# A change to a kernel

A Trainium2 kernel in raw Bass. Each change is traced through the code before it is run; then its result is given, and at the end why.

## The inputs

From the reference program:

~~~python
D_MODEL = 1024
BATCH = 1
SEQ = 512
DEPTH = 1
GRID_W = 64
CTX_LEN = 256
GLA_HEADS = 4
GLA_DK = 64
GLA_DV = 128
GLA_KEY = GLA_HEADS * GLA_DK
GLA_VAL = GLA_HEADS * GLA_DV
GLA_RANK = 16
GLA_CHUNK = 64
GATE_NORMALIZER = 16.0
POOL_WINDOWS = (2, 4, 8, 16)
POOL_GROUPS = 4
POOL_CH = 128
POOL_WIDTH = POOL_GROUPS * POOL_CH
N_BRANCHES = 2
N_EXPERTS = 16
D_EXPERT = 1024
EC_CAPACITY = 2
EPS = 1e-6
CTX_COLS = (GLA_KEY, GLA_VAL, GLA_RANK, GLA_RANK)
N_CTX_COLS = GLA_KEY + GLA_VAL + 2 * GLA_RANK
ALL_COLS = (N_CTX_COLS, GLA_KEY, GLA_VAL, POOL_WIDTH, N_BRANCHES * D_MODEL)
D_IN = N_CTX_COLS + GLA_KEY + GLA_VAL + POOL_WIDTH + N_BRANCHES * D_MODEL
DEPTH_2 = 2
HEAD_DIM = 64
ROPE_THETA = 10000.0
NORM_EPS = 1e-6
QUERY_BLOCK = 128
N_MEM = 256
SWA_HEADS = 8
SWA_KV_HEADS = 2
SWA_WINDOW = 128
NSA_HEADS = 8
NSA_KV_GROUPS = 2
NSA_CMP_BLOCK = 32
NSA_CMP_STRIDE = 16
NSA_SEL_BLOCK = 64
NSA_N_SEL = 16
NSA_WINDOW = 512
NSA_FORCE_BONUS = 1e4
MLA_HEADS = 8
N_BRANCH = 3
def setup_inputs(seed=0):
    out = dict(first_inputs(seed))
    for name, value in second_inputs(seed + 1).items():
        if name != "x":
            out[name + "_2"] = value
    return out
def setup_inputs(seed=0):
    import zlib
    import numpy as np
    out = dict(_drawn_inputs(seed))
    spreads = {}
    factors = {'ctx': 2.72,
     'c_ctx': 3.761,
     'norm1_g': 6.382,
     'norm2_g': 7.023,
     'b_decay': 6.935,
     'gla_norm_g': 8.0,
     'swa_sinks_2': 5.187,
     'nsa_pe_k_2': 8.0,
     'nsa_pe_v_2': 2.712,
     'mla_q_norm_2': 4.65,
     'mla_kv_norm_2': 2.802,
     'norm_xattn_2': 3.425}
    for name, (base, spread) in spreads.items():
        noise = np.random.default_rng([zlib.crc32(name.encode()), seed]).standard_normal(out[name].shape)
        drawn = base * np.exp(spread * noise) if base else spread * noise
        out[name] = jnp.asarray(drawn.astype(out[name].dtype))
    for name, factor in factors.items():
        out[name] = (out[name] * factor).astype(out[name].dtype)
    return out
~~~

## The kernel

This version passes the check below. Parts that the changes do not touch are left out, as marked.

~~~python
from contextlib import ExitStack
import concourse.bass as bass
from concourse import mybir
import numpy as np
F32 = mybir.dt.float32
I32 = mybir.dt.int32
U32 = mybir.dt.uint32
ALU = mybir.AluOpType
ACT = mybir.ActivationFunctionType
AX = mybir.AxisListType
P = 128
T, D, CTX, MEM = 512, 1024, 256, 256
KD, TT = D // P, T // P
# ... lines 14 to 16 left out
E, CAP, FE = 16, 2 * T // 16, 1024
LAYERS = 2
HEADS, HD = 8, 64
NCMP = (T - 32) // 16 + 1
# ... lines 21 to 34 left out
SLOTS = SLOTS_ONE + E * SLOTS_EXPERT + LAYERS * SLOTS_LAYER
def numbered(stages):
    first, n = {}, 0
    for name, count in stages:
        first[name] = n
# ... lines 40 to 48 stand in the diff
    ("kcvc", 2), ("b_fm", 12), ("cmp", 4), ("ot1", 4), ("merge1", 16),
    ("kr", 2), ("lat", 5), ("rms_q", 1), ("rms_kv", 1), ("q_fm", 16), ("k_fm", 8), ("v_mla", 4),
    ("ot2", 4), ("merge2", 16), ("out", 8),
    ("rms_x", 1), ("rms_m", 1), ("xq", 4), ("xk", 4), ("xv", 2), ("ot3", 4), ("xo", 8),
    ("rms_f", 1), ("gu", 2 * NFF), ("down", 8)])
BANKS = 3
BANK0 = 5
# ... lines 56 to 77 left out
def constants():
    c = np.zeros((P, N_CST), np.float32)
    r = np.arange(P)
    def put(arr, at, name, v):
        o, w = at[name]
        arr[:, o:o + w] = v
# ... lines 84 to 124 left out
def two_blocks(nc, stream, xT_d, ctxT_d, memT_d, pos_d, cst_d, cs1_d, cse_d, inv_d, pr1_d, pr2_d, out_d):
    ctx = ExitStack()
    with ctx:
        def sb(name, shape, dt=F32):
            return ctx.enter_context(nc.sbuf_tensor(name, shape, dt))
        def sem(name):
            return ctx.enter_context(nc.semaphore(name))
# ... lines 132 to 136 left out
        sq = sb("sq", [P, 2, T])
        rstd = sb("rstd", [P, 2, T])
        sig = sb("sig", [P, 2, T])
# ... lines 140 to 146 stand in the diff
            a = arena[:, where[0]:where[0] + n]
            where[0] += n
            assert where[0] <= ARENA, where[0]
            return a.rearrange(dims, **sizes) if dims else a
        pr1 = carve(N_PR1)
        mods = carve(96, "p (n c) -> p n c", c=2)
# ... lines 153 to 158 stand in the diff
        kall = kq[:, 0:1536].rearrange("p (m t) -> p m t", m=2)
        qx = kq[:, 1536:2560].rearrange("p (m t) -> p m t", m=2)
# ... lines 161 to 166 left out
        oT = arena[:, where[0] - 3072:where[0] - 1024].rearrange("p (m t) -> p m t", m=4)
        qm = carve(2048, "p (d t) -> p d t", d=4)
        km = carve(2048, "p (d t) -> p d t", d=4)
# ... lines 170 to 175 stand in the diff
        pa = [poolreg[:, 1280 + 1920 * b:1280 + 1920 * (b + 1)] for b in range(2)]
        posi = y[:, 7, :].bitcast(I32)
        yflat = y[:, :, :].rearrange("p k t -> p (k t)")
        inv = yflat[:, 0:2048].rearrange("p (g t) -> p g t", g=4)
        pT = yflat[:, 2048:4096].rearrange("p (g t) -> p g t", g=4)
        kdT = yflat[:, 0:3072].rearrange("p (m d c) -> p m d c", m=6, d=4)
# ... lines 182 to 199 stand in the diff
        pr2 = carve(N_PR2)
        Q = carve(4096, "p (m t) -> p m t", m=8)
        K = carve(4096, "p (m t) -> p m t", m=8)
        V = carve(2048)
        vtok = V[:, 0:TT * 408].rearrange("p (m n) -> p m n", m=TT)
        vmla = V.rearrange("p (m n) -> p m n", m=TT)
# ... lines 206 to 215 left out
        vcmp = carve(P)
# ... lines 217 to 222 left out
        def c_(name):
            o, w = CST[name]
            return cst[:, o:o + w]
        def p1(name, i=None):
            o, w = PR1[name]
            return pr1[:, o:o + w] if i is None else pr1[:, o + i:o + i + 1]
# ... lines 229 to 231 left out
        def ce_(name):
            o, w = CSE[name]
            return cse[:, o:o + w]
# ... lines 235 to 239 left out
        loaded_pos = sem("loaded_pos")
        loaded_pr2 = sem("loaded_pr2")
# ... lines 242 to 248 stand in the diff
        ctx_made = sem("ctx_made")
        gates_made = sem("gates_made")
# ... lines 251 to 261 left out
        o_squared = sem("o_squared")
        rstd_o = sem("rstd_o")
# ... lines 264 to 272 stand in the diff
        scored, biased, exped, cmp_masked = sem("scored"), sem("biased"), sem("exped"), sem("cmp_masked")
# ... lines 274 to 286 left out
            def bank(self, n):
                return bank[:, BANK0 + n % BANKS, :]
            def wait_made(self, eng, n):
                eng.wait_ge(self.made_sem, self.base + n + 1)
            def wait_taken(self, eng, n):
                eng.wait_ge(self.taken_sem, self.base + n + 1)
        def units():
            out = []
            for qt in range(TT):
                for hh in range(HEADS):
                    g, t = hh // 4, hh % 4
                    r = slice(64 * g, 64 * g + 64)
# ... lines 299 to 305 stand in the diff
                    for hh in range(HEADS):
                        g, t = hh // 4, hh % 4
                        r = slice(64 * g, 64 * g + 64)
                        u = dict(sec=1, qt=qt, h=hh, scale=HD ** -0.5, sink=None, gate=(qt, 3 * hh + branch),
# ... lines 310 to 333 stand in the diff
                u["nb"] = -(-u["nk"] // P)
# ... lines 335 to 343 left out
        def _(sp):
# ... lines 345 to 354 left out
        def _(pe):
            class Weights:
                def __init__(self, slots_before):
                    self.rot0, self.pos, self.seen, self.back = slots_before, 0, 0, 0
                def tile(self, n=1):
                    s = self.pos // SLOT
                    assert (self.pos + n - 1) // SLOT == s
                    if s == self.seen:
                        pe.wait_ge(landed[s % RING], self.rot0 * 16 + 16 * (s // RING + 1))
                        self.seen += 1
                    a = ring[:, s % RING, (self.pos % SLOT) * P:(self.pos % SLOT + n) * P]
                    self.pos += n
                    return a
# ... lines 368 to 371 left out
                def finish(self, tiles, slots):
# ... lines 373 to 379 left out
                    if n:
                        pe.drain().then_inc(slot_read, n)
            W = [None]
            N = [None]
            def mm(out, lhsT, rhs, start, stop, loose=False, hold=False):
                ins = pe.matmul(out, lhsT, rhs, start=start, stop=stop, skip_group_check=loose)
                return ins
            def release():
                n = W[0].pending()
                if n:
                    pe.drain().then_inc(slot_read, n)
            def begin(n):
                if n >= BANKS:
                    N[0].wait_taken(pe, n - BANKS)
                return N[0].bank(n)
# ... lines 395 to 408 left out
            def rms_sum(n, sq0, nk, width=T):
                b = begin(n)
                for k in range(nk):
                    pe.wait_ge(squared, sq0 + k + 1)
                    ins = mm(b[:, 0:width], c_("ones"), sq[:, k % 2, 0:width], k == 0, k == nk - 1)
                    ins.then_inc(summed, 1)
                pe.drain().then_inc(N[0].made_sem, 1)
            W[0] = Weights(0)
# ... lines 417 to 429 stand in the diff
            ch = lambda k: hc[:, k, :]
# ... lines 431 to 433 left out
            def gemm2(n):
                ws = [W[0].tile() for _ in range(KD)]
                for i, (src, w) in enumerate(((xh, T), (ch, CTX))):
# ... lines 437 to 439 left out
                    ins.then_inc(made1, 1)
# ... lines 441 to 451 left out
            for g in range(4):
                b = begin(n1("poolw", g))
                pe.wait_ge(pooled, g + 1)
                mm(b, pr1[:, pwo + P * g:pwo + P * (g + 1)], pT[:, g, :], True, True).then_inc(made1, 1)
            wuo = PR1["wup"][0]
            N[0].wait_taken(pe, n1("r", 1))
            for d in range(4):
                for i, (o, w) in enumerate(((CTX, T), (0, CTX))):
                    b = begin(n1("zk", 4 * d + i))
                    mm(b[:, 0:w], pr1[:, wuo + P * d:wuo + P * (d + 1)], rbuf[:, o:o + w], True, True
                       ).then_inc(made1, 1)
                pe.wait_ge(kd_made, d + 1)
                for i, (a, b_) in enumerate(((0, 4), (4, 6))):
# ... lines 465 to 467 left out
                    ins.then_inc(made1, 1)
            N[0].wait_taken(pe, n1("zk", 15))
            for i in range(11):
                for dr in range(2):
# ... lines 472 to 477 left out
                    ins.then_inc(made1, 1)
# ... lines 479 to 496 left out
            for u in range(17):
                if u < 16:
# ... lines 499 to 505 left out
                    ins.then_inc(made1, 1)
                if u >= 1:
                    intra(u - 1)
            for hh in range(4):
                b = begin(n1("rms_o", hh))
                pe.wait_ge(o_squared, hh + 1)
                mm(b, c_("ones"), osq[:, hh, :], True, True).then_inc(made1, 1)
# ... lines 513 to 527 left out
            for m in range(TT):
                for half in range(2):
# ... lines 530 to 532 left out
                    ins.then_inc(made1, 1)
# ... lines 534 to 539 left out
            ins.then_inc(made1, 1)
            b = begin(n1("affT"))
            pe.wait_ge(aff_made, 1)
            for m in range(TT):
                ins = pe.transpose(b[0:E, P * m:P * m + P], aff[:, 2, m, :], c_("ident"))
            ins.then_inc(made1, 1)
            b = begin(n1("slotT"))
            pe.wait_ge(slot_made, 1)
# ... lines 548 to 593 stand in the diff
                    ins = mm(b, yexp[:, p, P * t:P * t + P], selw[:, p, :], p == 0, p == 7)
                ins.then_inc(made1, 1)
            rms_sum(n1("rms_f"), 3 * KD, KD)
            with pe.Fori(0, LAYERS) as l:
                W[0] = Weights(l * (SLOTS_LAYER // RING) + (SLOTS_ONE + E * SLOTS_EXPERT) // RING)
# ... lines 599 to 602 left out
                def rope(name, n_tiles, rhs, nk, perm, raw, m=P):
                    for i, (what, j) in enumerate(rope_order(n_tiles)):
                        if what == "raw":
                            gemm(no(name, i), rhs, nk)
                        else:
                            b = begin(no(name, i))
                            N[0].wait_taken(pe, no(name, rope_order(n_tiles).index(("raw", j))))
                            mm(b[0:m, :], c_(perm)[0:m, 0:m], raw(j)[0:m], True, True).then_inc(made2, 1)
                def attend(sec):
                    us = SECTION[sec]
                    first = us[0]["n"]
                    for s in range(len(us) + 3):
                        if s < len(us):
# ... lines 616 to 619 left out
                            mm(bank[:, n % 2, 0:u["nk"]], u["q"], u["k"], True, True).then_inc(scored, 1)
# ... lines 621 to 633 left out
                        if 2 <= s <= len(us) + 1:
                            u = us[s - 2]
                            n = u["n"]
                            pe.wait_ge(turned_out, ub + n + 1)
                            if s - 2 >= 2:
# ... lines 639 to 645 stand in the diff
                            qt = us[s - 3]["qt"]
                            n = no(f"ot{sec}", qt)
                            if qt >= 2:
                                N[0].wait_taken(pe, n - 2)
                            b = bank[:, 6 + qt % 2, :]
                            pe.wait_ge(tok_done, l * 16 + 4 * sec + qt + 1)
# ... lines 652 to 678 left out
                mm(b[:, 0:NCMP], p2("w2k"), cmp1[:, 0, 0:NCMP], True, True).then_inc(made2, 1)
                b = begin(no("cmp", 3))
                mm(b[0:NCMP, 0:P], cmp1[:, 1, 0:NCMP], p2("w2v"), True, True).then_inc(made2, 1)
# ... lines 682 to 687 left out
                mm(b, c_("permM"), lat[:, 5, :], True, True).then_inc(made2, 1)
# ... lines 689 to 727 left out
            for k in range(KD):
                pe.wait_ge(squared, SQ_ONE + LAYERS * SQ_LAYER + k + 1)
                mm(b, c_("ones"), sq[:, k % 2, :], k == 0, k == KD - 1).then_inc(summed, 1)
            pe.drain().then_inc(made1, 1)
        @block.scalar
        def _(act):
# ... lines 734 to 741 left out
            def squares(src, nk, base, width=T, ready=None):
                for k in range(nk):
# ... lines 744 to 748 left out
                    act.activation(sq[:, k % 2, 0:width], src(k), ACT.Square).then_inc(squared, 1)
            def inv_root(N, n, slot_, features, width=T):
                N.wait_made(act, n)
                act.activation(rstd[:, slot_, 0:width], N.bank(n)[:, 0:width], ACT.Ln, bias=c_("eps"),
                               scale=1.0 / features).then_inc(N.taken_sem, 1)
                act.drain()
                act.activation(rstd[:, slot_, 0:width], rstd[:, slot_, 0:width], ACT.Exp, scale=-0.5
# ... lines 756 to 765 stand in the diff
            for g in range(4):
                N.wait_made(act, n1("g", g))
                act.activation(gT[:, g, :], N.bank(n1("g", g)), ACT.Silu).then_inc(taken1, 1)
            for d in range(4):
                act.wait_ge(la_in, d + 1)
                act.activation(las[:, 1, :], las[:, 0, :], ACT.Abs)
                act.drain()
                act.activation(las[:, 1, :], las[:, 1, :], ACT.Exp, scale=-1.0)
                act.drain()
# ... lines 775 to 789 left out
            for hh in range(4):
# ... lines 791 to 794 left out
                act.activation(rstd[:, hh % 2, :], N.bank(n), ACT.Ln, bias=c_("eps"), scale=1.0 / DV
                               ).then_inc(taken1, 1)
                act.drain()
# ... lines 798 to 809 left out
            squares(lambda k: x[:, k, :], KD, 2 * KD, ready=lambda k: N.wait_taken(act, n1("out", k)))
# ... lines 811 to 819 stand in the diff
                act.wait_ge(ang_made, i + 1)
                act.activation(c_t, s_, ACT.Sin, scale=0.5)
                act.activation(s_, s_, ACT.Sin).then_inc(sin_made, 1)
            with act.Fori(0, LAYERS) as l:
# ... lines 824 to 827 left out
                def attend(sec):
                    us = SECTION[sec]
                    for s in range(len(us) + 3):
# ... lines 831 to 842 left out
                        if 1 <= s <= len(us):
# ... lines 844 to 849 left out
                            act.activation(probsT[0:w, n % 2, 0:P * u["nb"]], bank[0:w, 2 + n % 2, 0:P * u["nb"]],
                                           ACT.Copy).then_inc(turned_out, 1)
                        if s >= 3 and us[s - 3]["last"]:
                            qt = us[s - 3]["qt"]
# ... lines 854 to 859 left out
                act.dma_start(pr2, pr2_d[bass.ds(l, 1)].rearrange("a p n -> p (a n)")).then_inc(loaded_pr2, 16)
# ... lines 861 to 863 left out
                act.activation(sgate, vtok[:, :, 384:408], ACT.Sigmoid).then_inc(sgate_made, 1)
# ... lines 865 to 867 left out
                for i in range(2):
# ... lines 869 to 871 left out
                    act.drain().then_inc(cmp_silu, 1)
# ... lines 873 to 898 left out
            act.wait_ge(made1, N_ONE + 1)
            act.activation(rstd[:, 0, :], bank[:, BANK0, :], ACT.Ln, bias=c_("eps"), scale=1.0 / D)
            act.drain()
# ... lines 902 to 904 left out
                act.dma_start(out_d[:, k, :], h[:, k, :]).then_inc(out_sem, 16)
# ... lines 906 to 911 stand in the diff
            for g, w in enumerate(WINDOWS):
                pool.wait_ge(pool_in, g + 1)
                u = pu[g].rearrange("p (r c) -> p r c", r=ROWS)
                src, at, lo = u, 0, 0
                s = 1
                lo, hi = 0, 80
                while s < w:
# ... lines 919 to 922 left out
                    pool.drain()
                    src, at, s = dst, 1 - at, 2 * s
                base = [pa[i].rearrange("p (r c) -> p r c", c=80)[:, :, 0:64] for i in range(2)]
                if at == 1:
                    keep = pa[1][:, 0:640].rearrange("p (r c) -> p r c", r=ROWS)
                    pool.tensor_copy(keep[:, :, 8:72], src[:, :, 8:72])
                    pool.drain()
                    src = keep
                pool.memset(pa[0], 0.0)
                pool.drain()
                pool.tensor_copy(base[0][:, 8:16, :], src[:, :, 8:72])
                pool.drain()
                src, at, s, lo, hi = base[0], 1, 1, 0, 24
                while s < w:
# ... lines 937 to 940 left out
                    pool.drain()
                    src, at, s = dst, 1 - at, 2 * s
                out = pT[:, g, :].rearrange("p (r c) -> p r c", r=ROWS)
                pool.tensor_tensor(out, src[:, 8:16, :], inv[:, g, :].rearrange("p (r c) -> p r c", r=ROWS), ALU.mult)
                pool.drain()
                pool.tensor_tensor(out, out, u[:, :, 8:72], ALU.subtract).then_inc(pooled, 1)
        @block.vector
        def _(dve):
            dr = dve.drain
            N = Numbers(ONE, made1, taken1, 0)
            n1 = N.no
            def take(N, n, out, src=None, m=P, width=512):
                N.wait_made(dve, n)
                dve.tensor_copy(out, N.bank(n)[0:m, 0:width] if src is None else src).then_inc(N.taken_sem, 1)
            def norm(src, dst, gain, slot_, nk, width=T, shift=None, inc=None):
# ... lines 956 to 960 left out
                if shift is not None:
                    dr()
                    for k in range(nk):
                        ins = dve.tensor_scalar(dst(k), dst(k), shift(k), None, ALU.add)
                        if inc is not None:
# ... lines 966 to 975 stand in the diff
                                         op0=ALU.add, op1=ALU.mult)
# ... lines 977 to 984 left out
            for g in range(4):
# ... lines 986 to 988 left out
                dve.tensor_copy(pu[g].rearrange("p (r c) -> p r c", r=ROWS)[:, :, 8:72],
                                N.bank(n1("pool", g)).rearrange("p (r c) -> p r c", r=ROWS)).then_inc(taken1, 1)
# ... lines 991 to 996 left out
            for j in range(2):
                N.wait_made(dve, n1("q", j))
                dve.tensor_scalar(qx[:, j, :], N.bank(n1("q", j)), DKH ** -0.5, None, ALU.mult).then_inc(taken1, 1)
# ... lines 1000 to 1002 left out
            for g in range(4):
                N.wait_made(dve, n1("poolw", g))
                dve.tensor_scalar(mixT[:, g, :], N.bank(n1("poolw", g)), p1("pool_scale", g), None, ALU.mult
                                  ).then_inc(taken1, 1)
            for d in range(4):
                if d >= 1:
                    dve.wait_ge(expo_out, d)
                for i, (o, w) in enumerate(((CTX, T), (0, CTX))):
                    n = n1("zk", 4 * d + i)
                    N.wait_made(dve, n)
                    dve.tensor_scalar(las[:, 0, o:o + w], N.bank(n)[:, 0:w], p1("b_decay", d), None, ALU.add
                                      ).then_inc(taken1, 1)
# ... lines 1015 to 1066 left out
            for u in range(16):
# ... lines 1068 to 1076 left out
                dr().then_inc(taken1, 1)
# ... lines 1078 to 1083 left out
            def merge(N, name, t, i, first, gate_no):
# ... lines 1085 to 1089 left out
                half = sig[:, (i // 2) % 2, :]
                if first:
                    dve.tensor_tensor(y[:, t, :], half, N.bank(n), ALU.mult).then_inc(N.taken_sem, 2)
                else:
                    dve.tensor_tensor(tmp[:, :], half, N.bank(n), ALU.mult)
                    dr()
                    dve.tensor_tensor(y[:, t, :], y[:, t, :], tmp[:, :], ALU.add).then_inc(N.taken_sem, 2)
# ... lines 1097 to 1099 left out
            for t in range(8):
                n = n1("out", t)
                N.wait_made(dve, n)
                dve.scalar_tensor_tensor(out=x[:, t, :], in0=N.bank(n), scalar=mods[:, 16 + t, 0:1], in1=x[:, t, :],
                                         op0=ALU.mult, op1=ALU.add).then_inc(taken1, 1)
# ... lines 1105 to 1115 left out
            dve.tensor_tensor(aff[:, 0, :, :], lg, stat[:, 0, :].rearrange("p (m o) -> p m o", o=1)
                              .to_broadcast([P, TT, E]), ALU.subtract).then_inc(taken1, 1)
# ... lines 1118 to 1123 left out
            dve.tensor_tensor(aff[:, 2, :, :], aff[:, 1, :, :], stat[:, 1, :].rearrange("p (m o) -> p m o", o=1)
                              .to_broadcast([P, TT, E]), ALU.mult).then_inc(aff_made, 1)
            N.wait_made(dve, n1("affT"))
            dve.tensor_copy(work, N.bank(n1("affT"))[0:E, :])
# ... lines 1128 to 1138 left out
            dve.tensor_tensor_scan(slot, work, mark, 0.0, ALU.mult, ALU.add)
            dr()
# ... lines 1141 to 1179 stand in the diff
                dr()
                dve.tensor_scalar(tmp[:, :], N.bank(a), ce_("cidx"), None, ALU.is_equal).then_inc(taken1, 1)
                dr()
                dve.tensor_tensor(selw[:, p, :], tmp[:, :], N.bank(b), ALU.mult).then_inc(taken1, 1)
            for t in range(8):
                n = n1("scatter", t)
                N.wait_made(dve, n)
                dve.scalar_tensor_tensor(out=x[:, t, :], in0=N.bank(n), scalar=mods[:, 40 + t, 0:1], in1=x[:, t, :],
                                         op0=ALU.mult, op1=ALU.add).then_inc(taken1, 1)
# ... lines 1189 to 1217 left out
            with dve.Fori(0, LAYERS) as l:
# ... lines 1219 to 1222 left out
                def rope(name, n_tiles, raw, out, cos_, sin_):
                    order = rope_order(n_tiles)
                    for i, (what, j) in enumerate(order):
# ... lines 1226 to 1232 left out
                        else:
                            dve.tensor_tensor(rope2, N.bank(n), sin_, ALU.mult)
                            dr()
                            dve.tensor_tensor(out(j), rope1[:, j % 2, :], rope2, ALU.add).then_inc(taken2, 1)
                def attend(sec):
                    us = SECTION[sec]
                    for s in range(len(us) + 2):
                        if s < len(us):
                            u = us[s]
                            n, nk, c8 = u["n"], u["nk"], slice(u["n"] % 8, u["n"] % 8 + 1)
# ... lines 1243 to 1245 left out
                                dve.tensor_tensor(S[:, nk - P:nk], S[:, nk - P:nk], c_("causal"), ALU.add)
# ... lines 1247 to 1262 left out
                            if u["kind"] == "cmp":
                                dve.wait_ge(exped, ub + n + 1)
                                dve.scalar_tensor_tensor(out=probs[:, n % 3, 0:nk], in0=probs[:, n % 3, 0:nk], scalar=1.0,
                                                         in1=c_("cmp_mul")[:, o:o + NCMP], op0=ALU.mult, op1=ALU.mult)
                                dr().then_inc(cmp_masked, 1)
                                dve.tensor_reduce(den[:, c8], probs[:, n % 3, 0:nk], AX.X, ALU.add)
# ... lines 1269 to 1275 stand in the diff
                                dve.tensor_tensor(den[:, c8], den[:, c8], esink[:, c8], ALU.add)
                                dr()
                            if u["kind"] == "cmp":
# ... lines 1279 to 1282 left out
                            if u["first"] and u["h"] == 0 and u["qt"] >= 2:
                                N.wait_made(dve, no(f"ot{sec}", u["qt"] - 2))
# ... lines 1285 to 1316 left out
                def blocks(i, name):
                    src = K[:, 2 + i, :]
                    win = bass.AP(tensor=src.tensor, offset=src.offset, ap=[list(src.ap[0]), [1, 32], [16, NCMP]])
                    dve.tensor_tensor(cmpb, win, p2(name).rearrange("p (j o) -> p j o", o=1)
                                      .to_broadcast([P, 32, NCMP]), ALU.add).then_inc(blocks_made, 1)
# ... lines 1322 to 1338 left out
                dve.tensor_tensor(lat[:, 5, :], rope1[:, 0, :], rope2, ALU.add).then_inc(taken2, 1)
# ... lines 1340 to 1355 left out
                def residual(name):
                    for t in range(8):
                        n = no(name, t)
                        N.wait_made(dve, n)
                        dve.tensor_tensor(x[:, t, :], N.bank(n), x[:, t, :], ALU.add).then_inc(taken2, 1)
# ... lines 1361 to 1387 left out
def weight_stream(w):
    stream = np.zeros((SLOTS, P, SLOT * P), np.float32)
    at = [0]
    def put(block, tiles=1):
        s, c = divmod(at[0], SLOT)
        stream[s, 0:block.shape[0], c * P:c * P + block.shape[1]] = block
        at[0] += tiles
    def fm(m, c0, k=KD, width=P):
        for i in range(k):
            put(m[P * i:P * i + P, c0:c0 + width])
    def columns_of(m, parts):
        return np.concatenate([m[:, a:b] for a, b in parts], axis=1)
    def quads(m, k):
        for i in range(k):
            put(m[P * i:P * i + P], 4)
# ... lines 1403 to 1410 stand in the diff
    fm(win, P)
    r = np.zeros((D, P), np.float32)
    r[:, 0:16], r[:, 32:48] = win[:, 768:784], win[:, 784:800]
    fm(r, 0)
# ... lines 1415 to 1419 left out
    for t in range(8):
        fm(win, 2080 + P * t)
        fm(w["w_gla_proj"][0], P * t, 4)
        fm(win, 3104 + P * t)
        fm(w["w_pool_proj"][0], P * t, 4)
    for t in range(8):
# ... lines 1426 to 1438 stand in the diff
        win = w["w_in_2"][l]
        def head_pairs(c0):
            for t in range(4):
                fm(columns_of(win, [(c0 + 64 * t, c0 + 64 * t + 64), (c0 + 64 * t + 256, c0 + 64 * t + 320)]), 0)
# ... lines 1443 to 1466 left out
        for hh in range(HEADS):
            fm(w["mla_w_q_b_2"][l], MLA_D * hh, 3, MLA_D)
        for hh in range(HEADS):
# ... lines 1470 to 1492 left out
def small_weights(w):
    p1 = np.zeros((P, N_PR1), np.float32)
    def put(arr, at, name, v):
        o, n = at[name]
        arr[:, o:o + n] = v
# ... lines 1498 to 1520 left out
def kernel(**inputs):
# ... lines 1522 to 1525 left out
    p1, p2 = small_weights(w)
# ... lines 1527 to 1540 left out
~~~

## The check

Each version is built for the chip and then run in the instruction-level simulator with its race detector on. The run must end, and the outputs must be finite and agree with the reference within bounds. A version can fail by a data race, a semaphore race, a deadlock, NaN or inf, wrong values, a read of memory that it has not written, or a refusal by the build. The simulator fills memory that was never written with NaN and refuses most reads of bytes that still belong to an earlier tile. The race detector takes semaphore waits and drains, with what follows from them, as order. Queue order serves between TensorE's matmuls and transposes, except in the row-tile case below; on another engine it does not order a compute instruction's write after an earlier compute instruction's read, whatever the distance. It also counts as data races, when nothing orders them, two engines on one PSUM bank and 32-partition quadrant, reads included; two matmuls from different row tiles of one tiling mode into one bank and quadrant; and two Pool instructions in which different Q7 cores both read or both write the same 16 partitions, the cores being counted from each operand's start partition. A wait on an engine's compute instruction covers its earlier compute instructions. Most reads of SBUF or PSUM bytes last written under another tensor's name are refused, padding included.

## Change 1, to the kernel above

~~~diff
--- before.py
+++ after.py
@@ -40,9 +40,9 @@
         n += count
     return first, n
 ONE, N_ONE = numbered([
-    ("ada", 1), ("rms_x", 1), ("rms_c", 1), ("pool", 4), ("k", 4), ("r", 2), ("q", 2), ("v", 6), ("g", 4),
+    ("ada", 3), ("adaT", 3), ("rms_x", 1), ("rms_c", 1), ("pool", 4), ("k", 4), ("r", 2), ("q", 2), ("v", 6), ("g", 4),
     ("poolw", 4), ("zk", 16), ("kv", 22), ("s", 16), ("rms_o", 4), ("merge", 32), ("out", 8),
-    ("rms_2", 1), ("h2k", 8), ("logits", 1), ("affT", 1), ("slotT", 1), ("selw", 16), ("scatter", 8),
+    ("rms_2", 1), ("h2k", 8), ("logits", 1), ("affT", 1), ("slotT", 1), ("gather", 16), ("selw", 16), ("scatter", 8),
     ("rms_f", 1)])
 LAY, N_LAY = numbered([
     ("rms_mix", 1), ("a_fm", 10), ("v", 4), ("ot0", 4), ("merge0", 16),
@@ -140,7 +140,7 @@
         tmp = sb("tmp", [P, T])
         y = sb("y", [P, KD, T])
         bank = ctx.enter_context(nc.psum_tensor("bank", [P, 8, 512], F32))
-        ARENA = 28000
+        ARENA = 28096
         arena = sb("arena", [P, ARENA])
         where = [0]
         def carve(n, dims=None, **sizes):
@@ -153,6 +153,7 @@
         amp = carve(24, "p (s n) -> p s n", s=3)
         moe_from = where[0]
         cs1 = carve(N_CS1)
+        c2 = carve(KD * 32, "p (k c) -> p k c", k=KD)
         hc = carve(2048, "p (k t) -> p k t", k=KD)
         qe = hc.rearrange("p k t -> p (k t)").rearrange("p (d t) -> p d t", d=4)
         kq = carve(2560)
@@ -170,6 +171,7 @@
         decay = carve(48, "p (d c) -> p d c", d=4)
         gT = carve(2048, "p (m t) -> p m t", m=4)
         mixT = carve(2048, "p (m t) -> p m t", m=4)
+        adar = arena[:, where[0] - 2048:where[0] - 512].rearrange("p (i n) -> p i n", i=3)
         poolreg = carve(6144)
         SS = poolreg.rearrange("p (d c e) -> p d c e", d=4, c=12)
         pu = [poolreg[:, 640 * (g % 2):640 * (g % 2) + 640] for g in range(4)]
@@ -182,18 +184,19 @@
         where[0] = moe_from
         cse = carve(N_CSE)
         h2k = carve(4096, "p (m n) -> p m n", m=TT)
-        xsT = carve(512, "p (k c) -> p k c", k=8)
-        aT = carve(512, "p (k c) -> p k c", k=8)
-        sg = carve(512)
-        selx = carve(TT * CAP, "p (m c) -> p m c", m=TT)
-        yexp = carve(8 * D, "p (e n) -> p e n", e=8)
-        selw = carve(8 * T, "p (e t) -> p e t", e=8)
+        xs_all = carve(8 * D, "p (e k c) -> p e k c", e=8, k=KD)
+        yexp = xs_all.rearrange("p e k c -> p e (k c)")
+        xsT = carve(D, "p (k c) -> p k c", k=KD)
+        sg = carve(2 * 512, "p (b n) -> p b n", b=2)
+        acts = carve(FE)
+        aT = carve(FE, "p (k c) -> p k c", k=8)
+        selx = carve(TT * E * CAP, "p (m e c) -> p m e c", m=TT, e=E)
+        selw = arena[:, where[0] - 8 * T:where[0]].rearrange("p (e t) -> p e t", e=8)
         rows = carve(4 * T, "p (a t) -> p a t", a=4)
         affT, work, slot, mark = [rows[0:E, i, :] for i in range(4)]
         aff = carve(3 * TT * E, "p (a m e) -> p a m e", a=3, m=TT)
         stat = carve(2 * TT, "p (a m) -> p a m", a=2)
-        slot_tok = carve(TT * 18, "p (m e) -> p m e", m=TT)
-        slot_col = carve(TT)
+        slot_tok = carve(TT * E, "p (m e) -> p m e", m=TT)
         top8 = carve(8)[0:E, :]
         where[0] = 0
         cosT, sinT, cosM, sinM = [carve(T) for _ in range(4)]
@@ -242,7 +245,7 @@
         loaded_mem = sem("loaded_mem")
         made1, taken1 = sem("made1"), sem("taken1")
         made2, taken2 = sem("made2"), sem("taken2")
-        c2_ready = sem("c2_ready")
+        c2_zero, c2_ready = sem("c2_zero"), sem("c2_ready")
         squared, summed = sem("squared"), sem("summed")
         rstd_made = sem("rstd_made")
         h_made = sem("h_made")
@@ -264,9 +267,10 @@
         o_made = sem("o_made")
         affx, affe = sem("affx"), sem("affe")
         aff_made, slot_made = sem("aff_made"), sem("slot_made")
-        sel_ready, xs_made, xs_taken = sem("sel_ready"), sem("xs_made"), sem("xs_taken")
+        sel_ready, xs_taken = sem("sel_ready"), sem("xs_taken")
         gate_made, up_made, silu_made = sem("gate_made"), sem("up_made"), sem("silu_made")
         a_ready, y_made, y_taken = sem("a_ready"), sem("y_made"), sem("y_taken")
+        a_turned, aT_ready = sem("a_turned"), sem("aT_ready")
         x_made = sem("x_made")
         ang_made, sin_made = sem("ang_made"), sem("sin_made")
         layer_done = sem("layer_done")
@@ -299,7 +303,7 @@
                     k0 = max(0, qt - 1)
                     out.append(dict(sec=0, qt=qt, h=hh, q=Q[r, t, P * qt:P * qt + P], k=K[r, 0, P * k0:P * (qt + 1)],
                                     nk=P * (qt + 1 - k0), scale=HD ** -0.5, kind="window",
-                                    v=[vtok[:, j, 64 * g:64 * g + 64] for j in range(k0, qt + 1)], sink=hh,
+                                    v=[vtok[:, j, 0:P] for j in range(k0, qt + 1)], vc=64 * g, sink=hh,
                                     gate=None, first=True, col=64 * hh, last=hh == HEADS - 1))
             for qt in range(TT):
                 for branch in range(3):
@@ -310,24 +314,24 @@
                                  first=branch == 0, col=64 * hh, last=branch == 2 and hh == HEADS - 1)
                         if branch == 0:
                             u.update(q=Q[r, t, P * qt:P * qt + P], k=cmp1[r, 2, 0:NCMP], nk=NCMP, kind="cmp",
-                                     v=[vcmp[0:NCMP, 64 * g:64 * g + 64]])
+                                     v=[vcmp[0:NCMP, :]], vc=64 * g)
                         else:
                             u.update(q=Q[r, 4 + t, P * qt:P * qt + P], k=K[r, branch - 1, 0:P * (qt + 1)],
-                                     nk=P * (qt + 1), kind="causal",
-                                     v=[vtok[:, j, 128 * branch + 64 * g:128 * branch + 64 * g + 64]
-                                        for j in range(qt + 1)])
+                                     nk=P * (qt + 1), kind="causal", vc=64 * g,
+                                     v=[vtok[:, j, P * branch:P * branch + P] for j in range(qt + 1)])
                         out.append(u)
             for qt in range(TT):
                 for hh in range(HEADS):
                     out.append(dict(sec=2, qt=qt, h=hh, q=Q[0:MLA_D, hh, P * qt:P * qt + P],
                                     k=K[0:MLA_D, hh, 0:P * (qt + 1)], nk=P * (qt + 1), scale=MLA_D ** -0.5,
-                                    kind="causal", v=[vmla[:, j, 64 * hh:64 * hh + 64] for j in range(qt + 1)],
+                                    kind="causal", v=[vmla[:, j, P * (hh // 2):P * (hh // 2) + P] for j in range(qt + 1)],
+                                    vc=64 * (hh % 2),
                                     sink=None, gate=None, first=True, col=64 * hh, last=hh == HEADS - 1))
             for qt in range(TT):
                 for hh in range(4):
                     out.append(dict(sec=3, qt=qt, h=hh, q=Q[:, hh, P * qt:P * qt + P], k=K[:, hh, 0:MEM], nk=MEM,
                                     scale=P ** -0.5, kind="full",
-                                    v=[vmla[:, j, P * hh:P * hh + P] for j in range(2)],
+                                    v=[vmla[:, j, P * hh:P * hh + P] for j in range(2)], vc=0,
                                     sink=None, gate=None, first=True, col=P * hh, last=hh == 3))
             for i, u in enumerate(out):
                 u["n"] = i
@@ -417,13 +421,21 @@
             N[0] = Numbers(ONE, made1, taken1, 0)
             n1 = N[0].no
             pe.wait_ge(c2_ready, 1)
-            for t in range(48):
+            for i in range(3):
+                b = begin(n1("ada", i))
                 for k in range(KD):
-                    ins = mm(bank[:, BANK0, 2 * t:2 * t + 2], W[0].tile(), p1("c2")[:, 2 * k:2 * k + 2],
-                             k == 0, k == KD - 1)
-                if t % 2:
-                    release()
-            pe.drain().then_inc(made1, 1)
+                    for j in range(4):
+                        ins = mm(b[32 * j:32 * j + 32, :], c2[:, k, :], W[0].tile(4), k == 0, k == KD - 1)
+                    if k < KD - 1:
+                        release()
+                ins.then_inc(made1, 1)
+                release()
+            for i in range(3):
+                N[0].wait_taken(pe, n1("ada", i))
+                b = begin(n1("adaT", i))
+                for q in range(4):
+                    ins = pe.transpose(b[:, P * q:P * q + P], adar[:, i, P * q:P * q + P], c_("ident"))
+                ins.then_inc(made1, 1)
             rms_sum(n1("rms_x"), 0, KD)
             rms_sum(n1("rms_c"), KD, KD, CTX)
             xh = lambda k: h[:, k, :]
@@ -548,46 +560,51 @@
             for m in range(TT):
                 ins = pe.transpose(b[:, E * m:E * m + E], slot[:, P * m:P * m + P], c_("ident")[0:E, 0:E])
             ins.then_inc(made1, 1)
-            def gather():
-                for k in range(KD):
+            for k in range(KD):
+                for half in range(2):
+                    b = begin(n1("gather", 2 * k + half))
                     for m in range(TT):
-                        ins = mm(bank[:, 0, CAP * k:CAP * k + CAP], h2k[:, m, P * k:P * k + P], selx[:, m, :],
+                        if k == 0 and half == 0:
+                            pe.wait_ge(sel_ready, m + 1)
+                        ins = mm(b, h2k[:, m, P * k:P * k + P],
+                                 selx[:, m, 8 * half:8 * half + 8, :].rearrange("p e c -> p (e c)"),
                                  m == 0, m == TT - 1)
-                ins.then_inc(xs_made, 1)
-            pe.wait_ge(sel_ready, 1)
-            gather()
+                    ins.then_inc(made1, 1)
+            N[0].wait_taken(pe, n1("gather", 15))
             with pe.Fori(0, E // 2) as pair:
                 W[0] = Weights(pair * (2 * SLOTS_EXPERT // RING) + SLOTS_ONE // RING)
-                for j in range(2):
-                    e = pair * 2 + j
-                    pe.wait_ge(xs_taken, e + 1)
-                    for b_no, made in ((1, gate_made), (2, up_made)):
-                        for f in range(8):
-                            for k in range(KD):
-                                ins = mm(bank[:, b_no, CAP * f:CAP * f + CAP], W[0].tile(), xsT[:, k, :],
-                                         k == 0, k == KD - 1)
-                            if f % 2:
-                                release()
-                        pe.drain().then_inc(made, 1)
-                    pe.wait_ge(sel_ready, e + 2)
-                    gather()
-                    pe.wait_ge(a_ready, e + 1)
-                    r = slice(64 * j, 64 * j + 64)
+                def both(b, lhs):
                     for k in range(8):
-                        w = [W[0].tile(4) for _ in range(2)]
-                        for half in range(2):
-                            ins = mm(bank[r, 3 + half, :], aT[:, k, :], w[half], k == 0, k == 7)
-                        if k % 2:
+                        for j in range(2):
+                            ins = mm(b[64 * j:64 * j + 64, :], lhs(k)[:, 64 * j:64 * j + 64], W[0].tile(4),
+                                     k == 0, k == 7)
+                        if k == 3:
                             release()
-                    pe.drain().then_inc(y_made, 1)
+                    return ins
+                pe.wait_ge(xs_taken, pair + 1)
+                for half in range(2):
+                    both(bank[:, half, :], lambda k: xsT[:, k, :]).then_inc(gate_made, 1)
+                    release()
+                    both(bank[:, 2 + half, :], lambda k: xsT[:, k, :]).then_inc(up_made, 1)
+                    release()
+                for half in range(2):
+                    pe.wait_ge(a_ready, pair * 2 + (half + 1))
+                    for k in range(4):
+                        ins = pe.transpose(bank[:, 4 + half, P * k:P * k + P],
+                                           acts[:, P * (4 * half + k):P * (4 * half + k) + P], c_("ident"))
+                    ins.then_inc(a_turned, 1)
+                pe.wait_ge(aT_ready, pair * 2 + 2)
+                for half in range(2):
+                    both(bank[:, 6 + half, :], lambda k: aT[:, k, :]).then_inc(y_made, 1)
+                    release()
                 W[0].finish(2 * TILES_EXPERT, 2 * SLOTS_EXPERT)
+            pe.wait_ge(y_taken, E)
             so = CSE["pairsel"][0]
             for p in range(8):
                 for i, src in enumerate((slot, affT)):
                     b = begin(n1("selw", 2 * p + i))
                     mm(b, cse[0:E, so + P * p:so + P * p + P], src, True, True).then_inc(made1, 1)
             N[0].wait_taken(pe, n1("selw", 15))
-            pe.wait_ge(y_taken, E)
             for t in range(8):
                 b = begin(n1("scatter", t))
                 for p in range(8):
@@ -639,7 +656,7 @@
                                 pe.wait_ge(o_taken, ub + n - 1)
                             for b in range(u["nb"]):
                                 w = min(P, u["nk"] - P * b)
-                                ins = mm(bank[:, 4 + n % 2, 0:u["w"]],
+                                ins = mm(bank[:, 4 + n % 2, 0:P],
                                          probsT[0:w, n % 2, P * b:P * b + P], u["v"][b], b == 0, b == u["nb"] - 1)
                             ins.then_inc(pv_made, 1)
                         if s >= 3 and us[s - 3]["last"]:
@@ -756,10 +773,11 @@
                                ).then_inc(rstd_made, 1)
             N = Numbers(ONE, made1, taken1, 0)
             n1 = N.no
-            act.activation(p1("c2"), p1("c2"), ACT.Silu).then_inc(c2_ready, 1)
+            act.wait_ge(c2_zero, 1)
+            act.activation(c2[:, :, 0:2], p1("c2").rearrange("p (k c) -> p k c", c=2), ACT.Silu).then_inc(c2_ready, 1)
             squares(lambda k: x[:, k, :], KD, 0)
             squares(lambda k: hc[:, k, :], KD, KD, CTX)
-            N.wait_taken(act, n1("ada"))
+            N.wait_taken(act, n1("adaT", 2))
             inv_root(N, n1("rms_x"), 0, D)
             inv_root(N, n1("rms_c"), 1, D, CTX)
             N.wait_taken(act, n1("v", 5))
@@ -811,9 +829,14 @@
             inv_root(N, n1("rms_2"), 0, D)
             act.wait_ge(affx, 1)
             act.activation(aff[:, 1, :, :], aff[:, 0, :, :], ACT.Exp).then_inc(affe, 1)
-            with act.Fori(0, E) as e:
-                act.wait_ge(gate_made, e + 1)
-                act.activation(sg, bank[:, 1, :], ACT.Silu).then_inc(silu_made, 1)
+            with act.Fori(0, E // 2) as pair:
+                for half in range(2):
+                    act.wait_ge(gate_made, pair * 2 + (half + 1))
+                    act.activation(sg[:, half, :], bank[:, half, :], ACT.Silu).then_inc(silu_made, 1)
+                for half in range(2):
+                    act.wait_ge(a_turned, pair * 2 + (half + 1))
+                    act.activation(aT[:, 4 * half:4 * half + 4, :].rearrange("p k c -> p (k c)"),
+                                   bank[:, 4 + half, :], ACT.Copy).then_inc(aT_ready, 1)
             squares(lambda k: x[:, k, :], KD, 3 * KD, ready=lambda k: N.wait_taken(act, n1("scatter", k)))
             inv_root(N, n1("rms_f"), 0, D)
             for i, (s_, c_t) in enumerate(((sinT, cosT), (sinM, cosM))):
@@ -906,6 +929,7 @@
             act.wait_ge(out_sem, 16 * KD)
         @block.gpsimd
         def _(pool):
+            pool.memset(c2, 0.0).then_inc(c2_zero, 1)
             pool.memset(poolreg, 0.0)
             pool.drain().then_inc(pool_zero, 1)
             pool.wait_ge(loaded_inv, 16)
@@ -966,10 +990,15 @@
                             ins.then_inc(inc, 1)
             dve.wait_ge(loaded, 16 * 5)
             dve.tensor_copy(gfinal[:, :], p1("gfinal"))
-            N.wait_made(dve, 0)
-            dve.tensor_tensor(mods, bank[:, BANK0, 0:96].rearrange("p (n c) -> p n c", c=2),
-                              p1("ada_b").rearrange("p (n c) -> p n c", c=1).to_broadcast([P, 48, 2]), ALU.add
-                              ).then_inc(taken1, 1)
+            for i in range(3):
+                take(N, n1("ada", i), adar[:, i, :])
+            for i in range(3):
+                n = n1("adaT", i)
+                N.wait_made(dve, n)
+                dve.tensor_tensor(mods[:, 16 * i:16 * i + 16, :].rearrange("p (j q) c -> p j q c", j=4),
+                                  N.bank(n).rearrange("p (q j r) -> p j q r", q=4, j=4)[:, :, :, 0:2],
+                                  p1("ada_b")[:, 16 * i:16 * i + 16].rearrange("p (j q c) -> p j q c", j=4, c=1)
+                                  .to_broadcast([P, 4, 4, 2]), ALU.add).then_inc(taken1, 1)
             dr()
             for i, (at, c, g) in enumerate(((8, 0, "g1"), (8, 1, "g1"), (32, 0, "g2"))):
                 dve.scalar_tensor_tensor(out=amp[:, i, :], in0=mods[:, at:at + 8, c], scalar=1.0, in1=p1(g),
@@ -1141,39 +1170,36 @@
             dve.tensor_tensor(slot, slot, mark, ALU.mult)
             dr()
             dve.tensor_scalar(slot, slot, 1.0, None, ALU.subtract).then_inc(slot_made, 1)
-            dve.memset(slot_tok, -1.0)
-            dr()
-            take(N, n1("slotT"), slot_tok[:, :, 0:E],
+            take(N, n1("slotT"), slot_tok,
                  src=N.bank(n1("slotT"))[:, 0:TT * E].rearrange("p (m e) -> p m e", m=TT))
             dr()
-            def select(e):
-                dve.tensor_copy(slot_col.rearrange("p (m e) -> p m e", e=1), slot_tok[:, :, bass.ds(e, 1)])
-                dr()
-                for m in range(TT):
-                    ins = dve.tensor_scalar(selx[:, m, :], ce_("iota"), slot_col[:, m:m + 1], None, ALU.is_equal)
-                dr().then_inc(sel_ready, 1)
-            def tokens():
-                dve.tensor_copy(xsT.rearrange("p k c -> p (k c)"), bank[:, 0, :]).then_inc(xs_taken, 1)
             dve.wait_ge(loaded_moe, 16)
-            select(0)
-            dve.wait_ge(xs_made, 1)
-            tokens()
-            select(1)
+            for m in range(TT):
+                dve.tensor_tensor(selx[:, m, :, :],
+                                  slot_tok[:, m, :].rearrange("p (e c) -> p e c", c=1).to_broadcast([P, E, CAP]),
+                                  ce_("iota").rearrange("p (e c) -> p e c", e=1).to_broadcast([P, E, CAP]),
+                                  ALU.is_equal).then_inc(sel_ready, 1)
+            for k in range(KD):
+                for half in range(2):
+                    take(N, n1("gather", 2 * k + half), xs_all[:, 4 * half:4 * half + 4, k, :],
+                         src=N.bank(n1("gather", 2 * k + half)).rearrange("p (e c) -> p e c", e=4))
+            dr()
             with dve.Fori(0, E // 2) as pair:
-                for j in range(2):
-                    e = pair * 2 + j
-                    dve.wait_ge(up_made, e + 1)
-                    dve.wait_ge(silu_made, e + 1)
-                    dve.tensor_tensor(aT.rearrange("p k c -> p (k c)"), sg, bank[:, 2, :], ALU.mult).then_inc(a_ready, 1)
-                    dve.wait_ge(xs_made, e + 2)
-                    tokens()
-                    select(e + 2)
-                    dve.wait_ge(y_made, e + 1)
-                    r = slice(64 * j, 64 * j + 64)
-                    for half in range(2):
-                        dve.tensor_copy(yexp[r, bass.ds(pair, 1), 512 * half:512 * half + 512],
-                                        bank[r, 3 + half:4 + half, :])
-                    dr().then_inc(y_taken, 1)
+                dve.tensor_copy(xsT.rearrange("p k c -> p (k c)"),
+                                xs_all[:, bass.ds(pair, 1), :, :].rearrange("p e k c -> p (e k c)")
+                                ).then_inc(xs_taken, 1)
+                for half in range(2):
+                    dve.wait_ge(up_made, pair * 2 + (half + 1))
+                    dve.wait_ge(silu_made, pair * 2 + (half + 1))
+                    dve.tensor_tensor(acts[:, 512 * half:512 * half + 512], sg[:, half, :], bank[:, 2 + half, :],
+                                      ALU.mult).then_inc(a_ready, 1)
+                dr()
+                for half in range(2):
+                    dve.wait_ge(y_made, pair * 2 + (half + 1))
+                    dve.tensor_copy(top8[:, half:half + 1], bank[0:E, 6 + half, 0:1])
+                    dve.tensor_copy(yexp[:, bass.ds(pair, 1), 512 * half:512 * half + 512],
+                                    bank[:, 6 + half:7 + half, :]).then_inc(y_taken, 1)
+                dr()
             for p in range(8):
                 a, b = n1("selw", 2 * p), n1("selw", 2 * p + 1)
                 N.wait_made(dve, b)
@@ -1269,7 +1295,7 @@
                         if s >= 2:
                             u = us[s - 2]
                             n, c8 = u["n"], slice(u["n"] % 8, u["n"] % 8 + 1)
-                            O = bank[:, 4 + n % 2, 0:u["w"]]
+                            O = bank[:, 4 + n % 2, u["vc"]:u["vc"] + u["w"]]
                             dst = otok[:, u["qt"] % 2, u["col"]:u["col"] + u["w"]]
                             dve.wait_ge(pv_made, ub + n + 1)
                             if u["sink"] is not None:
@@ -1403,8 +1429,10 @@
     def align(slots):
         at[0] = slots * SLOT
     ada, win = w["ada_w"][0], w["w_in"][0]
-    for t in range(48):
-        fm(ada, P * t)
+    for i in range(3):
+        for k in range(KD):
+            for j in range(4):
+                put(ada[P * k:P * k + P, 512 * (4 * i + j):512 * (4 * i + j + 1)], 4)
     for g in range(4):
         fm(win, 1568 + P * g)
     fm(win, 0)
@@ -1426,13 +1454,12 @@
         fm(w["w_out"][0], P * t)
     assert at[0] == TILES_ONE
     align(SLOTS_ONE)
-    for e in range(E):
-        for name in ("w_gate_e", "w_up_e"):
-            for f in range(8):
-                fm(w[name][0, e], P * f)
-        for k in range(8):
-            for half in range(2):
-                put(w["w_down_e"][0, e, P * k:P * k + P, 512 * half:512 * half + 512], 4)
+    for e in range(0, E, 2):
+        for half, name in ((0, "w_gate_e"), (0, "w_up_e"), (1, "w_gate_e"), (1, "w_up_e"),
+                           (0, "w_down_e"), (1, "w_down_e")):
+            for k in range(8):
+                for j in range(2):
+                    put(w[name][0, e + j, P * k:P * k + P, 512 * half:512 * half + 512], 4)
     for l in range(LAYERS):
         align(SLOTS_ONE + E * SLOTS_EXPERT + l * SLOTS_LAYER)
         start = at[0]
~~~

### Trace

1. The diff, hunk by hunk.
- Numbering: `ada` 1→3, `adaT` 3 and `gather` 16 are new, so N_ONE goes 164→185.
- ARENA 28000→28096. New `c2` (256 columns) after `cs1`; `adar` lies over the first 1536 columns of `mixT`.
- MoE carve: `xs_all`/`yexp` share bytes, `xsT` is 1024, `sg` has two halves, `acts`, `aT` 1024, `selx` 4096 with `selw` over it, `slot_tok` 64, no `slot_col`.
- Semaphores: `c2_zero`, `a_turned`, `aT_ready` added; `xs_made` removed.
- Attention units: `v` is 128 wide, with `vc` as the column offset.
- PE: ada in four 32-column tiles, transposes, gather through numbered banks, pair loop on banks 0 to 7; PV width P.
- ACT, Pool and DVE: matching producers and takers.
- `weight_stream`: new order for ada and the experts.

2. Ada stream and shapes. PE reads `W[0].tile(4)` for i, k, j, and the stream puts `ada[P*k.., 512*(4i+j)..]` in the same i, k, j order. Tiles: 3·8·4·4 = 384, equal to the old 48·8, so `assert at[0] == TILES_ONE` stands. Output `b[32*j:32*j+32, :]` has 32 partitions, and `c2[:, k, :]` has 32 columns over K=128. Starts 0, 32, 64 and 96 are legal column tiles. Does interleaving j under `k == 0` clear a neighbour's bits? The Trainium skill's PSUM page limits what a first matmul clears to the bank × quadrants written, so each j has its own region. No row tile differs, since K is 128 throughout.

3. Who writes `c2`? Pool `memset(c2, 0.0)` increments `c2_zero`; ACT waits 1 and writes `c2[:, :, 0:2]`, then `c2_ready`; PE waits 1. Columns 2 to 31 are zero through the chain Pool→ACT→PE. `p1("c2")` is read at the same point in ACT as before; its load wait lies in the left-out lines 734-741, which the diff does not alter. Closed.

4. Is the transposed index right? Row 32j+r, column 128q+p of `adar[:, i]` holds ada column 512(4i+j)+128q+p. After the transpose it is at partition p, column 128q+32j+r. The mods chunk is 4(4i+j)+q = 16i+4j+q. DVE reads `"p (q j r) -> p j q r"` with r 0:2, writes `"(j q) c"` at 16i, and adds `ada_b` at 16i+4j+q. All three are [P,4,4,2] with three free dims, and only one input is PSUM. For i=2, j=3, q=3 the chunk is 47, the last. Correct.

5. Banks and waits there. ada 0,1,2 → banks 5,6,7 with no wait; adaT is 3,4,5. PE waits for taken of ada i, and DVE takes all three before waiting for adaT 0, so there is no cycle. rms_x is number 6 and begins after taken of 3. ACT waits taken of `adaT` 2 (count 6) before its own increment, so the order of `taken1` increments is fixed. All 128 rows of `adar` are written before PE reads them. `mixT` is written only after made of poolw, later on PE's queue than the transposes. Is the identity loaded? DVE passes `dve.wait_ge(loaded, 16 * 5)` before its takes, which PE then waits for. Closed.

6. Hand-over to the layers. rms_f was 163 (163%3=1) and is now 184 (184%3=1), both bank 6. The shift of 21 is a multiple of 3, so the hand-over to the `LAY` numbers keeps its banks.

7. Select and gather. `take` writes `slot_tok` [P,4,16] from a source of the same shape, then `dr()`. Each `selx[:, m]` is [P,16,64] against the broadcast slot and iota of width CAP=64. `sel_ready` reaches 4, and PE waits 1..4 in the first group only; later groups follow on the same queue. The rhs is 8·64 = 512 columns, one bank. The view `(e c)`, e=4, gives c=128: experts 8half+2e' and +1, into pair 4half+e'. k=7, half=1 fills pairs 4..7 of k=7. `h2k` is covered: begin(slotT) already waited for h2k 7. `N[0].wait_taken(pe, n1("gather", 15))` frees banks 5..7 before the loop.

8. Expert stream. PE order is gate h0, up h0, gate h1, up h1, down h0, down h1, each k then j. The stream tuple has exactly that order. 6·64 = 384 tiles = 2·192. Release now comes every 32 tiles instead of 16. Could the ring starve? RING and SLOT are left out; `finish` still gets `2 * TILES_EXPERT`. Nothing printed shows a starved ring.

9. Loop semaphores. Pair 0: gate_made 1,2; up_made 1,2; silu_made 1,2; a_ready 1,2; a_turned 1,2; aT_ready 2; y_made 1,2; y_taken 1,2. Pair 3: the waits are 7 and 8. Pair 7: 15 and 16; y_taken ends at 16 = E. PE waits xs_taken pair+1, which DVE increments once per pair. No wait looks ahead of a producer blocked on it.

10. Reuse in the loop, pair 0→1. Banks 0,1 (ACT reads) and 2,3, 6,7 (DVE reads) are rewritten only after xs_taken=2, which follows `dr()` and DVE's waits on silu_made 2 and y_made 2. Banks 4,5: ACT's reads are covered by PE's aT_ready wait. `sg`: ACT's rewrite follows gate_made 3, itself after xs_taken 2. `acts`: DVE has waited y_made 2, behind the transposes. `aT`: a_turned 3 is behind the down matmuls. `xsT`: rewritten after y_made 2. ACT reading bank 0 beside PE writing bank 2 is a pair of different banks.

11. `yexp` over `xs_all`: does a write to pair p destroy tokens not yet used? DVE copies `xs_all[:, pair]` into `xsT`, then `dr()`, then writes `yexp[:, pair]`; pairs above p are untouched. The drain closes the write after read. The first read follows the `dr()` after the gather takes. The small copy to `top8` is [16,1] both sides; its old use is over, and the closing `dr()` separates trips.

12. Maths of the pair. gate and up are tokens × 512. `acts` blocks 4half+k turn into `aT[:, 4half+k, :]`, features × 128 tokens. Down takes columns 64j..64j+64 with expert 2p+j. `yexp` keeps the row layout 64j+c that `pairsel` already used. `selw` covers exactly the 4096 columns of `selx`, whose readers ended at gather 15. Before selw PE waits `y_taken` E, so banks 5 to 7 are free.

13. Space. The MoE carve is moe_from + N_CSE + 4096+8192+4·1024+4096+2048+192+8+64+8 = +22800, against 20508 before. N_PR1 and N_CSE are left out, so the total cannot be formed. SBUF grows by 384 bytes.

14. Attention. Is any of the 128 V columns unwritten? `vtok` 0:128, 128:256 and 256:384 were all read before through g=0,1; `vcmp` 0:128 and `vmla` pairs too. Head 5 of section 2 takes block 2, offset 64 = column 320 = 64·5. DVE reads `u["vc"]:u["vc"] + u["w"]`. The definition of `u["w"]` is left out; if it came from the width of `v`, it would be 128 and head 7 would reach column 576. No printed line shows that, and the diff keeps `w` apart from `vc`.

15. Weighing. No printed line yields a fault. The riskiest new access is the write of `yexp` over `xs_all`, closed by the `dr()` before the `y_made` waits. What remains is in unseen lines: `u["w"]`, ring depth and carve totals. The forecast is that the version passes.

Verdict before the run: it passes the check (chance of passing: 80 in 100).

### Result

The version passed the check.

## Why change 1 passed

A near version failed with a data race:

~~~text
PsumBankConflict: PSUM bank conflict (core 0): PE WRITE(bank) and the earlier DVE READ(bank) both use PSUM bank 6, partitions 0-31, and nothing orders them: the earlier instruction is DVE instruction #407 and engine PE is only synchronized with DVE instructions through #405.
Prior Instruction I-9510 : DVE TensorCopy out=[dt.float32@arena_set:R[DVE_tmp_9493][[28096, 128], [1, 512]]] in=[dt.float32@bank_set+3072:[[4096, 128], [1, 512]]]  update:S[y_taken]++1
[cut]
~~~

From that version to this one:

~~~diff
--- before.py
+++ after.py
@@ -599,4 +599,5 @@
                     release()
                 W[0].finish(2 * TILES_EXPERT, 2 * SLOTS_EXPERT)
+            pe.wait_ge(y_taken, E)
             so = CSE["pairsel"][0]
             for p in range(8):
@@ -605,5 +606,4 @@
                     mm(b, cse[0:E, so + P * p:so + P * p + P], src, True, True).then_inc(made1, 1)
             N[0].wait_taken(pe, n1("selw", 15))
-            pe.wait_ge(y_taken, E)
             for t in range(8):
                 b = begin(n1("scatter", t))
~~~

The easiest place to break is the exit from the pair loop. The down projection now accumulates in banks 6 and 7, which belong to the numbered rotation of `BANK0` 5 with three banks. The first `selw` group is number 160, and 160 % 3 = 1 gives bank 6. Its `begin` waits only for the take of number 157, a `gather` group taken before the loop, so the rotation knows nothing of the `yexp` copies. `pe.wait_ge(y_taken, E)` before the `selw` loop closes this: 8 pairs × 2 halves give 16, and the sixteenth increment covers the earlier DVE reads.

The near version had that wait only after `selw` 15. Its message names DVE `I-9510`, a 512-column copy from `bank_set+3072` (6 × 512, bank 6) that updates `y_taken`, and a PE write to bank 6. The PE instruction's id is not shown; it is likely the first `selw` matmul. PE was synchronized with DVE only through #405, and the read is #407.

In the kernel before the change, `y_taken` was also awaited late, but the experts used banks 0 to 4, apart from the rotation's 5 to 7. The deciding rule, that two engines on one bank and quadrant need order, is stated by the checker and by the Trainium skill's PSUM page.

On a chip. No chip run of this version is shown, and a pass in the simulator leaves that open.

The trace in hindsight. The forecast was right. Step 12 decided it: "Before selw PE waits `y_taken` E, so banks 5 to 7 are free", backed by step 9's count of 16. The totals recount: 164 to 185 groups, 384 tiles, and 22800 against 20508 columns. Step 15 ranked the `yexp` over `xs_all` overlay as riskiest, while the near run broke on the banks. Steps 8, 13 and 14 left ring depth, carve totals and `u["w"]` to left-out lines; the pass settles these for this build. Step 11's remark that the old use of `top8` is over also rests on left-out lines.

To carry over. When a change moves hand-assigned PSUM results into banks that a numbered rotation also uses, compute the bank of the first numbered group after them and check that a wait on the hand-assigned readers comes before it. The rotation's own waits cover its takes and the taking engine's compute instructions before them, not hand-assigned readers that come after the take awaited.
